# A change to a kernel

A Trainium2 kernel in raw Bass. Each change is traced through the code before it is run; then its result is given, and at the end why.

## The inputs

From the reference program:

~~~python
D_MODEL = 1024
BATCH = 1
SEQ = 1024
DEPTH = 2
N_EVEN = (DEPTH + 1) // 2
N_ODD = DEPTH // 2
NORM_EPS = 1e-6
A_HEADS = 4
A_DK = 128
A_DV = 128
A_WIDTH = A_HEADS * A_DK
A_CHUNK = 32
B_HEADS = 4
B_HD = 128
B_WIDTH = B_HEADS * B_HD
B_DILATIONS = ((128, 1), (512, 4), (2048, 16))
ROPE_THETA = 10000.0
IN_AB_WIDTH = 4 * A_WIDTH + 3 * B_WIDTH
MIX_WIDTH = A_WIDTH + B_WIDTH
C_GROUP = 16
C_GROUPS = D_MODEL // C_GROUP
C_STATE = 64
C_CHUNK = 128
C_MIN_NEG_RE = -1e-4
MEM_LEN = 256
X_HEADS = 4
X_HD = D_MODEL // X_HEADS
D_FF = -(-8 * D_MODEL // (3 * 256)) * 256
kernel_name = "hybrid_hgrn2_dilated_s5_block"
_drawn_inputs = setup_inputs
def setup_inputs(seed: int = 0) -> dict:
    key = jax.random.key(seed)
    ks = jax.random.split(key, 24)
    f32 = jnp.float32
    nrm = lambda k, shape, scale: jax.random.normal(k, shape, f32) * scale
    return {
        "x": nrm(ks[0], (BATCH, SEQ, D_MODEL), 1.0),
        "mem": nrm(ks[1], (BATCH, MEM_LEN, D_MODEL), 1.0),
        "norm_w": 1.0 + nrm(ks[2], (DEPTH, 6, D_MODEL), 0.05),
        "mem_norm_w": 1.0 + nrm(ks[3], (DEPTH, D_MODEL), 0.05),
        "ab_w_in": nrm(ks[4], (N_EVEN, D_MODEL, IN_AB_WIDTH), D_MODEL ** -0.5),
        "ab_w_out": nrm(ks[5], (N_EVEN, MIX_WIDTH, D_MODEL), MIX_WIDTH ** -0.5),
        "hgrn_lb_logits": nrm(ks[6], (DEPTH + 1, A_WIDTH), 0.1),
        "hgrn_out_norm_w": 1.0 + nrm(ks[7], (N_EVEN, A_WIDTH), 0.05),
        "s5_lambda_re": -0.5 + nrm(ks[8], (N_ODD, C_GROUPS, C_STATE), 0.01),
        "s5_lambda_im": np.pi * jnp.arange(C_STATE, dtype=f32) + nrm(ks[9], (N_ODD, C_GROUPS, C_STATE), 0.01),
        "s5_log_dt": jax.random.uniform(ks[10], (N_ODD, C_GROUPS), f32, math.log(1e-3), math.log(1e-1)),
        "s5_b_re": nrm(ks[11], (N_ODD, C_GROUPS, C_STATE, C_GROUP), (2 * C_GROUP) ** -0.5),
        "s5_b_im": nrm(ks[12], (N_ODD, C_GROUPS, C_STATE, C_GROUP), (2 * C_GROUP) ** -0.5),
        "s5_c_re": nrm(ks[13], (N_ODD, C_GROUPS, C_GROUP, C_STATE), 2.0 ** -0.5),
        "s5_c_im": nrm(ks[14], (N_ODD, C_GROUPS, C_GROUP, C_STATE), 2.0 ** -0.5),
        "s5_d": nrm(ks[15], (N_ODD, D_MODEL), 1.0),
        "s5_w_glu": nrm(ks[16], (N_ODD, D_MODEL, 2 * D_MODEL), D_MODEL ** -0.5),
        "xattn_wq": nrm(ks[17], (DEPTH, D_MODEL, D_MODEL), D_MODEL ** -0.5),
        "xattn_wkv": nrm(ks[18], (DEPTH, D_MODEL, 2 * D_MODEL), D_MODEL ** -0.5),
        "xattn_wo": nrm(ks[19], (DEPTH, D_MODEL, D_MODEL), D_MODEL ** -0.5),
        "ffn_w_in": nrm(ks[20], (DEPTH, D_MODEL, 2 * D_FF), D_MODEL ** -0.5),
        "ffn_w_out": nrm(ks[21], (DEPTH, D_FF, D_MODEL), D_FF ** -0.5),
    }
def setup_inputs(seed=0):
    import zlib
    import numpy as np
    out = dict(_drawn_inputs(seed))
    spreads = {}
    factors = {}
    for name, (base, spread) in spreads.items():
        noise = np.random.default_rng([zlib.crc32(name.encode()), seed]).standard_normal(out[name].shape)
        drawn = base * np.exp(spread * noise) if base else spread * noise
        out[name] = __import__('jax').numpy.asarray(drawn.astype(out[name].dtype))
    for name, factor in factors.items():
        out[name] = (out[name] * factor).astype(out[name].dtype)
    return out
~~~

## The kernel

This version passes the check below. Parts that the changes do not touch are left out, as marked.

~~~python
from contextlib import ExitStack, contextmanager
import concourse.bass as bass
import numpy as np
from concourse import mybir
F32 = mybir.dt.float32
F32R = mybir.dt.float32r
ALU = mybir.AluOpType
ACT = mybir.ActivationFunctionType
AX = mybir.AxisListType.X
ds = bass.ds
P = 128
D = 1024
L = 1024
LAYERS = 2
KT = D // P
HALF = 512
MEM = 256
# ... lines 18 to 20 left out
HEADS = 4
# ... lines 22 to 25 left out
X_SCALE = 256 ** -0.5
AW = 512
GR = 64
# ... lines 29 to 41 left out
C_ID = 0
C_CAUSAL = C_ID + P
C_BLK = C_CAUSAL + P
C_SIGN = C_BLK + 4
C_LOGC = C_SIGN + 4
C_COS = C_LOGC + L
C_SIN = C_COS + L
C_FIRST = C_SIN + L
# ... lines 50 to 57 left out
class Counts:
# ... lines 59 to 63 left out
    def at(self, name, k=1):
        return self.c[name].next(k)
# ... lines 66 to 68 left out
    def repeat(self, n, **per):
        with self.eng.Fori(0, n) as i:
            for name, c in self.c.items():
                c.i, c.per, c.base = i, per.get(name, 0), c.n
            yield i
            for name, c in self.c.items():
                assert c.n - c.base == c.per, (name, c.n - c.base, c.per)
                c.i, c.n = None, c.base + c.per * n
def program(nc, t):
    with ExitStack() as ctx:
        def place(name, shape, dt, at):
            return nc.alloc_sbuf_tensor_at(name, shape, dt, offset=BASE + at)
        BASE = (nc.sbuf_base + 31) // 32 * 32
        KB = 1024
# ... lines 83 to 96 left out
        eps = place("eps", [P, 2], F32, 161 * KB + 640)
        lbt = place("lbt", [P, 8 * HEADS], F32, 161 * KB + 704)
        root8 = place("root8", [P, KT], F32, 161 * KB + 832)
        rstd_m = place("rstd_m", [P, MEM], F32, 162 * KB)
# ... lines 101 to 115 left out
        cosr = place("cosr", [P, L], F32, A0 + 20 * KB)
        sinr = place("sinr", [P, L], F32, A0 + 24 * KB)
        logc = place("logc", [P, L], F32, A0 + 28 * KB)
        first = place("first", [P, L], F32, A0 + 32 * KB)
        states = place("states", [P, 8, P], F32, A0 + 36 * KB)
        M0 = A0 + 40 * KB
        ktok = place("ktok", [P, P], F32, M0)
        vtok = place("vtok", [P, 2, P], F32, M0 + 512)
        X0 = M0 + 1536
        causal = place("causal", [P, P], F32, X0)
        scm = place("scm", [P, 2, P], F32, X0 + 512)
        blk = place("blk", [P, 4], F32, X0 + 1536)
        dec = place("dec", [P, NCH], F32, X0 + 1536 + 32)
        hp = place("hp", [P, HEADS, 3], F32, X0 + 1536 + 160)
        cur = place("cur", [P, 3], F32, X0 + 1536 + 224)
        stat = place("stat", [P, 2, 4], F32, X0 + 1536 + 256)
        vblk = acc[:, 0:512].rearrange("p (c v) -> p c v", c=4)
        hid_hi = place("hid_hi", [P, 4, L], F32R, A0)
        hid_lo = place("hid_lo", [P, 4, L], F32R, A0 + 16 * KB)
        gate = place("gate", [P, L], F32, A0 + 32 * KB)
        f_act = place("act", [P, L], F32, A0 + 36 * KB)
        m_hi = place("m_hi", [P, KT, MEM], F32R, A0)
        m_lo = place("m_lo", [P, KT, MEM], F32R, A0 + 8 * KB)
        xq = place("xq", [P, 2, L], F32, A0 + 16 * KB)
        xk = place("xk", [P, 2, MEM], F32, A0 + 24 * KB)
        xv = place("xv", [P, 2, MEM], F32, A0 + 26 * KB)
        xvt = place("xvt", [P, 2, MEM], F32, A0 + 28 * KB)
        xp = place("xp", [P, 2, 2, MEM], F32, A0 + 36 * KB + 64)
        xpT = [place(f"xpT{i}", [P, 2, HALF], F32, A0 + (32, 40)[i] * KB + 64 * i) for i in range(2)]
        xstat = place("xstat", [P, 2, 4, 2], F32, A0 + 36 * KB)
        m_raw = place("m_raw", [P, KT, MEM], F32, A0 + 36 * KB + 64)
        m_sq = place("m_sq", [P, KT, MEM], F32, 96 * KB)
# ... lines 148 to 156 left out
        sv = place("sv", [P, 16, GR], F32, A0 + 1024)
# ... lines 158 to 164 left out
        dt_ = [place(f"dt{i}", [P, SB + 1, P], F32, A0 + 8704 * i) for i in range(2)]
        w15 = [place(f"w15_{i}", [P, P], F32, A0 + 17408 + 512 * i) for i in range(2)]
        kpad = place("kpad", [16, 8, 23 * GC], F32, A0 + 18432)
        tz = [place(f"tz{i}", [P, 8, 2 * P], F32, (A0 + 30208, 152 * KB)[i]) for i in range(2)]
        ar_b = place("ar_b", [P, GR], F32, A0 + 41 * KB)
        sai_b = place("sai_b", [P, 2, GR], F32, A0 + 41 * KB + 256)
        sc1 = place("sc1", [P, 2, GR], F32, A0 + 41 * KB + 768)
        sc2 = place("sc2", [P, 2, GR], F32, A0 + 41 * KB + 1280)
# ... lines 173 to 179 stand in the diff
                 "ao_out s_full s_max p_exp p_sum p_ready t_full t_out bo_full bo_out vt_full vt_out o_sq o_stat "
                 "o_root o_done rope_done s5_in s5_exp s5_mag s5_abs s5_trig s5_made s5_kept  x_sent ops_in ops_out0 ops_out1 x_back u_done u_out0 u_out1 u_in0 u_in1 wt_in0 wt_in1 wr_done dr_done m1_full m1a_out m1b_out x_full x_out pw_in d_in0 d_in1 k_full k_out t_in0 t_in1 yt_full yt_out scan_done y2_full y2_out y_sent0 y_sent1 yT_in0 yT_in1 g_in g_done sg_done glu_done m_hi_done m_ready silu_done hid_done hid_hi_done hid_ready")
        sems = {n: ctx.enter_context(nc.semaphore(n)) for n in names.split()}
        s = type("Sems", (), sems)
        block = ctx.enter_context(nc.Block())
        def nw(layer, which, k):
            c = NW + (layer * 6 + which) * KT + k
            return par[:, c:c + 1]
        con = t["con"]
        xv_d = t["xT"].rearrange("(k p) t -> p k t", p=P)
        mem_d = t["memT"].rearrange("(k p) t -> p k t", p=P)
        out_d = t["out"].rearrange("(k p) t -> p k t", p=P)
        def w_view(name, layer=0):
            return t[name][layer].rearrange("(k p) n -> p k n", p=P)
        def col8(ap, parity):
            return ap[:, parity].rearrange("p (k n) -> p k n", k=KT)
        def col2(ap, parity):
            return ap[:, parity].rearrange("p (k n) -> p k n", k=2)
# ... lines 198 to 225 stand in the diff
                w.skip("w_ready")
            wout = w_view("ab_w_out")
            with w.repeat(KT // 2, w_ready=2) as i:
                for j in range(2):
                    columns(j, wout, i * (2 * P) + j * P)
            for layer in range(LAYERS):
                wq, wkv, wo = w_view("xattn_wq", layer), w_view("xattn_wkv", layer), w_view("xattn_wo", layer)
                with w.repeat(HEADS, w_ready=6) as h:
                    for j in range(2):
                        columns(j, wq, h * MEM + j * P)
                    for j in range(2):
                        columns(j, wkv, h * MEM + j * P)
                    for j in range(2):
                        columns(j, wkv, h * MEM + (D + j * P))
                with w.repeat(KT // 2, w_ready=2) as i:
# ... lines 241 to 252 left out
                with w.repeat(FC // 2, w_ready=12) as i:
# ... lines 254 to 327 left out
            sp.dma_start(out_d, x[:]).then_inc(s.out_done, 16)
            sp.wait_ge(s.out_done, 16)
        @block.scalar
        def _(act):
            w = Counts(act, sems)
            A = nc.scalar.activation
            def split(parity):
                act.wait_ge((s.w_load0, s.w_load1)[parity], w.at(f"w_load{parity}", 16))
                act.wait_ge(s.w_used, w.at("w_used"))
                A(w_hi[:, parity], w_raw[:, parity], ACT.Copy).then_inc(s.w_hi_done, 1)
            def factor(pre):
                if pre:
                    act.wait_ge(s.sq_free, w.at("acc_sum", KT))
                else:
                    act.wait_ge(s.stat_full, w.at("stat_full"))
                    w.skip("acc_sum", KT)
                A(root8[:], wide[1][:, 0:KT], ACT.Sqrt, bias=eps[:, 0:1], scale=1.0 / D).then_inc(s.sqrt_done, 1)
                for lo_, hi_ in ((0, HALF), (HALF, L)):
                    act.wait_ge(s.spread_full, w.at("spread_full"))
                    ins = A(rstd[:, lo_:hi_], wide[0][:, lo_:hi_], ACT.Copy)
                ins.then_inc(s.rstd_done, 1)
            def prenorm(layer, which, k):
                A(h_hi[:, k], x[:, k], ACT.Copy, scale=nw(layer, which, k)).then_inc(s.hi_done, 1)
                act.wait_ge(s.sq_free, w.at("sq_free"))
                A(sq[:, k % 2], x[:, k], ACT.Square).then_inc(s.sq_done, 1)
            def boundary(layer, which, s5=False):
                factor(False)
                for k in range(KT):
                    act.wait_ge(s.x_done, w.at("x_done"))
                    if which is not None:
                        prenorm(layer, which, k)
                    if s5:
                        act.wait_ge(s.sq_free, w.at("sq_free"))
                        A(sq[:, k % 2], x[:, k], ACT.Square).then_inc(s.sq_done, 1)
                if which is not None or s5:
                    factor(True)
# ... lines 364 to 366 left out
            def out_projection():
                with w.repeat(KT // 2, product=2, w_used=2, w_load0=16, w_load1=16, sq_free=2) as i:
                    for j in range(2):
                        act.wait_ge(s.w_used, w.at("product"))
                        act.wait_ge(s.sq_free, w.at("sq_free"))
                        A(sq[:, j], lin[j][:], ACT.Square).then_inc(s.sq_done, 1)
                        A(y[:, ds(i * 2 + j, 1)].rearrange("p k t -> p (k t)"), lin[j][:],
                          ACT.Copy).then_inc(s.lin_free, 1)
                        split(j)
# ... lines 376 to 390 stand in the diff
            A(sv[:, 0], sp_in[:, 2], ACT.Exp).then_inc(s.s5_exp, 1)
            act.wait_ge(s.s5_mag, w.at("s5_mag"))
            A(sv[:, 3], sv[:, 1], ACT.Exp).then_inc(s.s5_abs, 1)
            A(sv[:, 4], sv[:, 2], ACT.Abs).then_inc(s.s5_abs, 1)
# ... lines 395 to 402 stand in the diff
                act.wait_ge(s.w_used, w.at("product"))
                split(0)
                act.wait_ge(s.w_used, w.at("product"))
                split(1)
                act.wait_ge(s.lin_free, w.at("lin_out", 2))
                A(zf[:], zf[:], ACT.Exp, scale=-1.0).then_inc(s.f_exp, 1)
                act.wait_ge(s.w_used, w.at("product"))
                split(0)
                act.wait_ge(s.f_sig, w.at("f_sig"))
                A(ge[:], zf[:], ACT.Ln).then_inc(s.f_log, 1)
                A(gk[:], zf[:], ACT.Copy, scale=-1.0, bias=1.0).then_inc(s.f_kept, 1)
# ... lines 414 to 416 left out
                A(zf[:], gb[:], ACT.Exp, scale=-1.0).then_inc(s.b_neg, 1)
                act.wait_ge(s.w_used, w.at("product"))
                split(1)
                act.wait_ge(s.q_dec, w.at("q_dec"))
                act.wait_ge(s.b_left, w.at("b_left"))
                A(ge[:], ge[:], ACT.Exp).then_inc(s.b_left_exp, 1)
                act.wait_ge(s.lin_free, w.at("lin_out", 2))
                A(gb[:], zg[:], ACT.Exp, scale=-1.0).then_inc(s.g_exp, 1)
                act.wait_ge(s.w_used, w.at("product"))
                split(0)
                w.skip("lin_out", 3)
                w.skip("w_used")
                act.wait_ge(s.w_used, w.at("product", 3))
                split(0)
                split(1)
                def a_out(T):
                    act.wait_ge(s.ao_full, w.at("ao_full"))
                    A(zi[:, T * P:(T + 1) * P], lin[1][:, 0:P], ACT.Copy).then_inc(s.ao_out, 1)
                def b_out(T):
                    act.wait_ge(s.bo_full, w.at("bo_full"))
                    A(y[:, ds(h + HEADS, 1), T * P:(T + 1) * P].rearrange("p k t -> p (k t)"),
                      lin[1][:, HALF:HALF + P], ACT.Copy).then_inc(s.bo_out, 1)
                def tile_out(T):
                    a_out(T)
                    act.wait_ge(s.t_full, w.at("t_full"))
                    A(probT[:, 0:T + 1].rearrange("p k q -> p (k q)"), wide[1][:, 0:(T + 1) * P],
                      ACT.Copy).then_inc(s.t_out, 1)
                    b_out(T)
                act.wait_ge(s.vt_full, w.at("vt_full"))
                A(vtok_b[:].rearrange("p k d -> p (k d)"), wide[1][:], ACT.Copy).then_inc(s.vt_out, 1)
                for T in range(KT):
                    W = (T + 1) * P
                    act.wait_ge(s.s_max, w.at("s_max"))
# ... lines 450 to 454 left out
                act.wait_ge(s.ao_out, w.at("ao_out", 8))
                A(ge[:], zi[:], ACT.Square).then_inc(s.o_sq, 1)
                act.wait_ge(s.o_stat, w.at("o_stat"))
                A(ge[:], wide[0][:], ACT.Sqrt, bias=eps[:, 0:1], scale=1.0 / P).then_inc(s.o_root, 1)
            act.wait_ge(s.o_done, w.at("o_done", HEADS))
            act.dma_start(x[:], xv_d).then_inc(s.x_in, 16)
            act.wait_ge(s.bo_out, w.at("bo_out", KT * HEADS))
# ... lines 462 to 464 left out
            for layer in range(LAYERS):
                act.dma_start(m_raw[:], mem_d).then_inc(s.mem_in, 16)
                act.wait_ge(s.mem_in, w.at("mem_in", 16))
                for k in range(KT):
                    c = MNW + layer * KT + k
                    A(m_hi[:, k], m_raw[:, k], ACT.Copy, scale=par[:, c:c + 1]).then_inc(s.m_hi_done, 1)
                with w.repeat(HEADS, product=6, w_used=6, w_load0=48, w_load1=48, vt_full=1, s_max=4, t_full=4,
                              bo_full=4) as h:
                    for j in range(6):
                        act.wait_ge(s.w_used, w.at("product"))
                        split(j % 2)
                    act.wait_ge(s.vt_full, w.at("vt_full"))
                    A(xvt[:].rearrange("p k d -> p (k d)"), wide[0][:, 0:HALF], ACT.Copy).then_inc(s.vt_out, 1)
                    def softmax(p):
                        act.wait_ge(s.s_max, w.at("s_max"))
                        for i in range(2):
                            c = (p % 2) * HALF + i * MEM
                            ins = A(xp[:, p % 2, i], wide[0][:, c:c + MEM], ACT.Exp, bias=xstat[:, p % 2, 1, i:i + 1],
                                    scale=X_SCALE, accum_out=xstat[:, p % 2, 2, i:i + 1])
                        ins.then_inc(s.p_exp, 1)
                    def transposed(p):
                        act.wait_ge(s.t_full, w.at("t_full"))
                        A(xpT[p // 2][:, :, (p % 2) * MEM:(p % 2 + 1) * MEM],
                          wide[1][:, (p % 2) * HALF:(p % 2 + 1) * HALF].rearrange("p (k q) -> p k q", k=2),
                          ACT.Copy).then_inc(s.t_out, 1)
                    def output(half):
                        for j in range(2):
                            act.wait_ge(s.bo_full, w.at("bo_full"))
                            A(y[:, ds(h * 2 + j, 1), half * HALF:(half + 1) * HALF].rearrange("p k t -> p (k t)"),
                              lin[half][:, j * HALF:(j + 1) * HALF], ACT.Copy).then_inc(s.bo_out, 1)
# ... lines 495 to 504 left out
                act.wait_ge(s.bo_out, w.at("bo_out", 4 * HEADS))
# ... lines 506 to 508 left out
                def up(c):
                    for j in range(2):
                        act.wait_ge(s.w_used, w.at("product"))
                        split(0)
                        act.wait_ge(s.lin_free, w.at("lin_out"))
                        A(f_act[:], gate[:], ACT.Silu).then_inc(s.silu_done, 1)
                        act.wait_ge(s.w_used, w.at("product"))
# ... lines 516 to 519 left out
                def down(c, last):
                    for j in range(2):
                        act.wait_ge(s.w_used, w.at("product"))
                        if not last:
                            split(j)
                        if c == FC - 1:
                            for n in range(4 * j, 4 * j + 4):
                                act.wait_ge(s.out_free, w.at("sum_out"))
                                act.wait_ge(s.sq_free, w.at("sq_free"))
                                A(sq[:, n % 2], y[:, n], ACT.Square).then_inc(s.sq_done, 1)
# ... lines 530 to 549 left out
                A(kpad[:, :, 0:7 * GC], ident[0:16, 0:112].unsqueeze(1).to_broadcast([16, 8, 112]), ACT.Copy,
                  scale=0.0)
# ... lines 552 to 582 left out
                with w.repeat(KT // 2, product=4, w_used=4, w_load0=32, w_load1=32, glu_done=2, sq_free=2) as i:
                    for b in range(2):
                        act.wait_ge(s.w_used, w.at("product"))
                        split(0)
                        act.wait_ge(s.w_used, w.at("product"))
# ... lines 588 to 591 left out
                        A(sq[:, b], y[:, ds(i * 2 + b, 1)].rearrange("p k t -> p (k t)"),
                          ACT.Square).then_inc(s.sq_done, 1)
# ... lines 594 to 596 left out
        def _(dve):
# ... lines 598 to 602 left out
            def split(parity):
                dve.wait_ge(s.w_hi_done, w.at("w_hi_done"))
                V.tensor_tensor(w_lo[:, parity], w_raw[:, parity], w_hi[:, parity].bitcast(F32),
                                ALU.subtract).then_inc(s.w_ready, 1)
            def factor():
                dve.wait_ge(s.sqrt_done, w.at("sqrt_done"))
                step(V.reciprocal(root8[:], root8[:]))
                for a in (0, 4):
                    V.tensor_tensor(acc[:, a * P:(a + 4) * P].rearrange("p (t n) -> p t n", n=P),
                                    ident[:].unsqueeze(1).to_broadcast([P, 4, P]),
                                    root8[:, a:a + 4].unsqueeze(2).to_broadcast([P, 4, P]), ALU.mult).then_inc(s.diag_done, 1)
            def low(src, k, scale=None):
                dve.wait_ge(s.hi_done, w.at("hi_done"))
                if scale is None:
                    V.tensor_tensor(h_lo[:, k], src[:, k], h_hi[:, k].bitcast(F32), ALU.subtract).then_inc(s.h_ready, 1)
                else:
                    V.scalar_tensor_tensor(h_lo[:, k], src[:, k], scale, h_hi[:, k].bitcast(F32), ALU.mult,
                                           ALU.subtract).then_inc(s.h_ready, 1)
            def natural(ap):
                return ap.rearrange("p (s j) -> p j s", s=SB)
            def boundary(layer, post, nlayer, pre, blocked=False):
                factor()
                w.skip("rstd_done")
                for k in range(KT):
# ... lines 627 to 630 left out
                    V.scalar_tensor_tensor(xk_, tk, nw(layer, post, k), xk_, ALU.mult,
                                           ALU.add).then_inc(s.x_done, 1)
                    if pre is not None and k:
                        low(x, k - 1, nw(nlayer, pre, k - 1))
                w.skip("x_done", KT)
                if pre is not None:
                    low(x, KT - 1, nw(nlayer, pre, KT - 1))
                    factor()
                    dve.wait_ge(s.rstd_done, w.at("rstd_done"))
            def split_y():
                for k in range(KT):
                    low(y, k)
            def out_projection():
                with w.repeat(KT // 2, w_hi_done=2):
                    for j in range(2):
                        split(j)
                w.skip("lin_out", KT)
                w.skip("product", KT)
            V.memset(ones[:], 1.0)
            V.memset(eps[:, 1:2], float(np.pi / 2))
            V.memset(eps[:, 0:1], EPS).then_inc(s.setup, 1)
            dve.wait_ge(s.par_in, w.at("par_in", 32))
            lg = par[:, LBL:LBL + 3 * HEADS]
            step(V.tensor_tensor(lbt[:, 0:4], lg[:, 0:4], lg[:, 4:8], ALU.max))
# ... lines 655 to 668 stand in the diff
            step(V.reciprocal(lbt[:, 20:24], lbt[:, 16:20]))
            step(V.tensor_tensor(hp[:, :, 0], lbt[:, 4:8], lbt[:, 20:24], ALU.mult))
            step(V.tensor_scalar(hp[:, :, 1], hp[:, :, 0], -1.0, 1.0, ALU.mult, ALU.add))
            step(V.tensor_copy(hp[:, :, 2], par[:, ONW:ONW + HEADS]))
            dve.wait_ge(s.s5_in, w.at("s5_in", 32))
            dve.wait_ge(s.s5_exp, w.at("s5_exp"))
            step(V.tensor_scalar(sv[:, 7], sp_in[:, 0], -1e-4, None, ALU.min))
            V.tensor_tensor(sv[:, 1], sv[:, 0], sv[:, 7], ALU.mult)
            step(V.tensor_tensor(sv[:, 2], sv[:, 0], sp_in[:, 1], ALU.mult))
            step(V.tensor_scalar(sv[:, 12], sv[:, 2], 1.0 / TWO_PI, None, ALU.mult))
            step(V.tensor_scalar(sv[:, 12], sv[:, 12], ROUND, None, ALU.add))
            step(V.tensor_scalar(sv[:, 12], sv[:, 12], -ROUND, None, ALU.add))
            for part in TURN:
                step(V.scalar_tensor_tensor(sv[:, 2], sv[:, 12], -part, sv[:, 2], ALU.mult, ALU.add))
            V.tensor_scalar(sv[:, 2], sv[:, 2], PI_IN, -PI_IN, ALU.min, ALU.max).then_inc(s.s5_mag, 1)
            dve.wait_ge(s.s5_trig, w.at("s5_trig", 2))
            step(V.tensor_tensor(sv[:, 8], sv[:, 3], sv[:, 6], ALU.mult))
            step(V.tensor_tensor(sv[:, 13], sv[:, 3], sv[:, 5], ALU.mult))
            step(V.tensor_scalar(sv[:, 9], sv[:, 13], sgn[:, 0:1], None, ALU.mult))
            step(V.tensor_scalar(sv[:, 14], sv[:, 8], -1.0, None, ALU.add))
            step(V.tensor_tensor(sv[:, 0], sv[:, 7], sv[:, 7], ALU.mult))
            step(V.tensor_tensor(sv[:, 1], sp_in[:, 1], sp_in[:, 1], ALU.mult))
            step(V.tensor_tensor(sv[:, 0], sv[:, 0], sv[:, 1], ALU.add))
            step(V.reciprocal(sv[:, 0], sv[:, 0]))
            step(V.tensor_tensor(sv[:, 1], sv[:, 14], sv[:, 7], ALU.mult))
            step(V.tensor_tensor(sv[:, 2], sv[:, 13], sp_in[:, 1], ALU.mult))
            step(V.tensor_tensor(sv[:, 1], sv[:, 1], sv[:, 2], ALU.add))
            step(V.tensor_tensor(sv[:, 10], sv[:, 1], sv[:, 0], ALU.mult))
            step(V.tensor_tensor(sv[:, 1], sv[:, 13], sv[:, 7], ALU.mult))
            step(V.tensor_tensor(sv[:, 2], sv[:, 14], sp_in[:, 1], ALU.mult))
# ... lines 699 to 710 stand in the diff
                dve.wait_ge(s.w_used, w.at("product"))
                V.tensor_tensor(zq[:], lin[0][:], rstd[:], ALU.mult).then_inc(s.lin_free, 1)
                split(0)
                dve.wait_ge(s.w_used, w.at("product"))
                V.tensor_tensor(zf[:], lin[1][:], rstd[:], ALU.mult).then_inc(s.lin_free, 1)
                split(1)
                dve.wait_ge(s.f_exp, w.at("f_exp"))
                step(V.tensor_scalar(zf[:], zf[:], 1.0, None, ALU.add))
                step(V.reciprocal(zf[:], zf[:]))
                V.tensor_scalar(zf[:], zf[:], cur[:, 1:2], cur[:, 0:1], ALU.mult, ALU.add).then_inc(s.f_sig, 1)
                dve.wait_ge(s.w_used, w.at("product"))
                V.tensor_tensor(zi[:], lin[0][:], rstd[:], ALU.mult).then_inc(s.lin_free, 1)
                split(0)
                dve.wait_ge(s.f_log, w.at("f_log"))
                V.tensor_tensor_scan(gb[:], first[:], ge[:], 0.0, ALU.mult, ALU.add).then_inc(s.b_scan, 1)
                dve.wait_ge(s.b_exp, w.at("b_exp"))
                V.tensor_copy(dec[:], ge[:].rearrange("p (c t) -> p c t", t=CH)[:, :, CH - 1])
                V.tensor_tensor(zq[:], zq[:], ge[:], ALU.mult).then_inc(s.q_dec, 1)
                dve.wait_ge(s.w_used, w.at("product"))
                V.tensor_tensor(zg[:], lin[1][:], rstd[:], ALU.mult).then_inc(s.lin_free, 1)
                split(1)
                for j, dst in ((0, bq), (1, bk)):
                    dve.wait_ge(s.w_used, w.at("product"))
                    V.tensor_tensor(dst[:], lin[j][:], cosr[:], ALU.mult)
                    V.tensor_tensor(prob[0:64, 0], lin[j][64:128, :], sinr[64:128, :], ALU.mult)
                    V.tensor_tensor(prob[64:128, 0], lin[j][0:64, :], sinr[0:64, :], ALU.mult).then_inc(s.lin_free, 1)
                    dve.wait_ge(s.lin_free, w.at("lin_out", (5, 1)[j]))
                    V.tensor_tensor(dst[:], dst[:], prob[:, 0], ALU.add).then_inc(s.rope_done, 1)
                    dve.wait_ge(s.rope_done, w.at("rope_done"))
                    if j == 0:
                        split(0)
                dve.sem_inc(s.w_ready, 1)
                dve.wait_ge(s.w_used, w.at("product"))
                V.tensor_tensor(prob[:, 1], lin[0][:], rstd[:], ALU.mult).then_inc(s.lin_free, 1)
                dve.wait_ge(s.lin_free, w.at("lin_out"))
# ... lines 746 to 749 left out
                for T in range(KT):
# ... lines 751 to 759 left out
                    V.tensor_copy(ktok[:], lin[0][:, 2 * P:3 * P]).then_inc(s.a1_out, 1)
                    step(V.tensor_tensor_reduce(prob[:, T % 2, 0:W], wide[0][:, 0:W], logc[:, L - W:L], 1.0, -3e38,
                                                ALU.add, ALU.max, stat[:, T % 2, 0:1]))
                    V.tensor_scalar(stat[:, T % 2, 1:2], stat[:, T % 2, 0:1], -B_SCALE, None, ALU.mult).then_inc(s.s_max, 1)
                    dve.wait_ge(s.ctr_full, w.at("ctr_full"))
                    for c in range(4):
# ... lines 766 to 770 left out
                        else:
                            ins.then_inc(s.st_done, 1)
                            dve.wait_ge(s.st_done, w.at("st_done"))
                    dve.wait_ge(s.p_exp, w.at("p_exp"))
                    V.reciprocal(stat[:, T % 2, 3:4], stat[:, T % 2, 2:3]).then_inc(s.p_sum, 1)
                dve.wait_ge(s.ao_full, w.at("ao_full", 2))
                dve.wait_ge(s.o_root, w.at("o_root"))
# ... lines 778 to 784 left out
            dve.wait_ge(s.bo_out, w.at("bo_out", KT * HEADS))
            split_y()
            out_projection()
            dve.wait_ge(s.x_in, w.at("x_in", 16))
            boundary(0, 1, 0, 2)
            for layer in range(LAYERS):
# ... lines 791 to 795 left out
                with w.repeat(HEADS, product=6, w_hi_done=6, s_full=4, p_exp=4, v_step=4):
                    for j in range(6):
                        dve.wait_ge(s.w_used, w.at("product"))
                        if j < 2:
                            V.tensor_tensor(xq[:, j], lin[j][:], rstd[:], ALU.mult).then_inc(s.lin_free, 1)
                        else:
                            V.tensor_tensor((xk, xv)[j // 4][:, j % 2], lin[j % 2][:, 0:MEM], rstd_m[:],
                                            ALU.mult).then_inc(s.lin_free, 1)
                        split(j % 2)
                    def largest(p):
# ... lines 806 to 809 left out
                        V.tensor_scalar(xstat[:, p % 2, 1], xstat[:, p % 2, 0], -X_SCALE, None,
                                        ALU.mult).then_inc(s.s_max, 1)
                    largest(0)
                    largest(1)
                    for p in range(4):
                        dve.wait_ge(s.p_exp, w.at("p_exp"))
                        V.reciprocal(xstat[:, p % 2, 3], xstat[:, p % 2, 2]).then_inc(s.p_sum, 1)
# ... lines 817 to 819 left out
                dve.wait_ge(s.bo_out, w.at("bo_out", 4 * HEADS))
# ... lines 821 to 823 left out
                def up(c):
                    for j in range(2):
                        dve.wait_ge(s.w_used, w.at("product"))
                        V.tensor_tensor(gate[:], lin[0][:], rstd[:], ALU.mult).then_inc(s.lin_free, 1)
                        w.skip("lin_out")
                        split(0)
                        dve.wait_ge(s.w_used, w.at("product"))
                        dve.wait_ge(s.silu_done, w.at("silu_done"))
                        V.tensor_tensor(gate[:], lin[1][:], rstd[:], ALU.mult).then_inc(s.lin_free, 1)
                        dve.wait_ge(s.lin_free, w.at("lin_out"))
# ... lines 834 to 838 left out
                def down(c, last):
                    for j in range(2):
                        for n in range(4 * j, 4 * j + 4):
                            if n % 4 == 3:
                                dve.wait_ge(s.w_used, w.at("product"))
                            else:
                                dve.wait_ge(s.out_full, w.at("out_full"))
# ... lines 846 to 862 left out
                dve.wait_ge(s.rstd_done, w.at("rstd_done"))
# ... lines 864 to 916 left out
                with w.repeat(KT // 2, w_hi_done=4, sg_done=2, glu_done=2, product=4) as i:
                    for b in range(2):
                        dve.wait_ge(s.w_used, w.at("product"))
                        split(0)
                        dve.wait_ge(s.w_used, w.at("product"))
# ... lines 922 to 925 left out
                        dve.sem_inc(s.lin_free, 2)
# ... lines 927 to 930 left out
        def _(pool):
            w = Counts(pool, sems)
            G = nc.gpsimd
            def sum_squares():
                for k in range(KT):
                    pool.wait_ge(s.sq_done, w.at("sq_done"))
# ... lines 937 to 941 left out
            def boundary(pre=True):
                pool.wait_ge(s.rstd_done, w.at("rstd_done"))
# ... lines 944 to 948 left out
                if pre:
                    pool.wait_ge(s.rstd_done, w.at("rstd_done"))
# ... lines 951 to 955 left out
            def operators():
                pool.wait_ge(s.h_ready, w.at("h_ready", 5 * KT))
                pool.dma_start(t["x_d"].rearrange("(k p) t -> p k t", p=P), x[:]).then_inc(s.x_sent, 16)
                pool.wait_ge(s.x_sent, w.at("x_sent", 16))
                pool.dma_start(pc[:], t["pc_d"]).then_inc(s.ops_in, 16)
# ... lines 961 to 1018 left out
            with w.repeat(HEADS, b_neg=1, q_dec=1, b_left_exp=1, p_sum=8):
                pool.wait_ge(s.b_neg, w.at("b_neg"))
                G.tensor_tensor(zf[:], zf[:], gk[:], ALU.mult).then_inc(s.k_inv, 1)
                pool.wait_ge(s.q_dec, w.at("q_dec"))
# ... lines 1023 to 1026 left out
                G.tensor_tensor(gk[:], gk[:], ge[:], ALU.mult).then_inc(s.k_end, 1)
                for T in range(KT):
                    W = (T + 1) * P
                    pool.wait_ge(s.p_sum, w.at("p_sum"))
                    G.tensor_tensor(prob[:, T % 2, 0:W], prob[:, T % 2, 0:W],
                                    stat[:, T % 2, 3:4].to_broadcast([P, W]), ALU.mult).then_inc(s.p_ready, 1)
            sum_squares()
            boundary()
            for layer in range(LAYERS):
                with w.repeat(HEADS, p_sum=4):
                    for p in range(4):
                        pool.wait_ge(s.p_sum, w.at("p_sum"))
                        G.tensor_tensor(xp[:, p % 2], xp[:, p % 2], xstat[:, p % 2, 3].unsqueeze(2).to_broadcast([P, 2, MEM]),
                                        ALU.mult).then_inc(s.p_ready, 1)
# ... lines 1041 to 1072 left out
        def _(pe):
            w = Counts(pe, sems)
            MM = nc.tensor.matmul
            for sem in (s.w_used, s.w_ready, s.lin_free, s.out_free, s.sq_free, s.x_out, s.y2_out):
# ... lines 1077 to 1083 left out
            def linear(parity, a_h, a_l, spans=TOK, used=1, ahead=None):
                pe.wait_ge(s.w_ready, w.at("w_split"))
                pe.wait_ge(s.lin_free, w.at("lin_free"))
# ... lines 1087 to 1091 left out
                ins.then_inc(s.w_used, used)
# ... lines 1093 to 1097 left out
            def spread():
                for lo_, hi_ in TOK:
                    pe.wait_ge(s.diag_done, w.at("diag_done"))
                    MM(wide[0][:, lo_:hi_], ones[:], acc[:, lo_:hi_], start=True, stop=True).then_inc(s.spread_full, 1)
            def post_norm():
                pe.wait_ge(s.sq_free, w.at("acc_sum", KT))
                token_sums(acc, True, True).then_inc(s.stat_full, 1)
                w.skip("sq_done", KT)
                spread()
            def pre_sums(k):
                pe.wait_ge(s.sq_done, w.at("sq_done"))
                token_sums(sq[:, k % 2], k == 0, k == KT - 1).then_inc(s.sq_free, 1)
                w.skip("acc_sum")
            def arriving(k):
                pe.wait_ge(s.h_ready, w.at("h_ready"))
            def arriving_normed(k):
                pre_sums(k)
                arriving(k)
            def spread_midway(k):
                if k == KT // 2:
                    spread()
            def first_pair():
                linear(0, h_hi, h_lo, ahead=arriving_normed)
                linear(1, h_hi, h_lo, ahead=spread_midway)
            def out_projection():
                linear(0, h_hi, h_lo, ahead=arriving)
                linear(1, h_hi, h_lo)
                with w.repeat(KT // 2 - 1, w_split=2, lin_free=2):
                    for j in range(2):
                        linear(j, h_hi, h_lo)
                w.skip("lin_out", KT)
                post_norm()
            pe.wait_ge(s.sq_done, w.at("sq_done"))
            for k in range(KT):
# ... lines 1132 to 1144 stand in the diff
                pe.wait_ge(s.k_inv, w.at("k_inv"))
                pe.wait_ge(s.k_end, w.at("k_end"))
                pe.wait_ge(s.rope_done, w.at("rope_done", 2))
                def a_tile(T):
                    c = slice(T * P, (T + 1) * P)
                    MM(lin[0][:, 0:P], zf[:, c], zq[:, c], start=True, stop=True)
                    nc.tensor.transpose(lin[0][:, P:2 * P], zi[:, c], ident[:])
                    nc.tensor.transpose(lin[0][:, 2 * P:3 * P], gk[:, c], ident[:]).then_inc(s.a1_full, 1)
                def b_scores(T):
                    if T:
                        pe.wait_ge(s.s_max, w.at("s_max"))
# ... lines 1156 to 1160 left out
                def a_output(T):
                    pe.wait_ge(s.st_done, w.at("st_done"))
                    if T:
                        pe.wait_ge(s.ao_out, w.at("ao_out"))
# ... lines 1165 to 1170 left out
                def b_output(T):
                    pe.wait_ge(s.t_out, w.at("t_out"))
                    if T:
                        pe.wait_ge(s.bo_out, w.at("bo_out"))
# ... lines 1175 to 1177 left out
                def b_transposes(T):
                    pe.wait_ge(s.p_ready, w.at("p_ready"))
                    if T == 0:
                        pe.wait_ge(s.vt_out, w.at("vt_out"))
# ... lines 1182 to 1184 left out
                for T in range(KT + 1):
# ... lines 1186 to 1195 left out
                    if T < KT:
                        pe.wait_ge(s.a1_out, w.at("a1_out"))
                        MM(lin[0][:, HALF:L], ktok[:], vblk.rearrange("p c v -> p (c v)"), start=True,
                           stop=True).then_inc(s.ctr_full, 1)
                    if T:
                        b_output(T - 1)
                pe.wait_ge(s.s_max, w.at("s_max"))
                pe.wait_ge(s.o_sq, w.at("o_sq"))
                for lo_, hi_ in TOK:
                    ins = MM(wide[0][:, lo_:hi_], ones[:], ge[:, lo_:hi_], start=True, stop=True)
                ins.then_inc(s.o_stat, 1)
# ... lines 1207 to 1212 stand in the diff
                    if first:
                        first_pair()
                    for j in range(6):
                        if j == 2:
                            pe.wait_ge(s.m_ready, KT * (layer + 1))
                        if j < 2:
                            if not first:
                                linear(j, h_hi, h_lo)
                        else:
                            linear(j % 2, m_hi, m_lo, ((0, MEM),))
                    pe.wait_ge(s.lin_free, w.at("lin_out", 6))
# ... lines 1224 to 1228 left out
                    pe.wait_ge(s.vt_out, w.at("vt_out"))
                    def scores(p):
                        if p >= 2:
                            pe.wait_ge(s.p_exp, w.at("p_exp"))
                        for i in range(2):
                            c, q = (p % 2) * HALF + i * MEM, 2 * p + i
                            for j in range(2):
                                ins = MM(wide[0][:, c:c + MEM], xq[:, j, q * P:(q + 1) * P], xk[:, j], start=j == 0, stop=j == 1)
                        ins.then_inc(s.s_full, 1)
                    def transposes(p):
                        pe.wait_ge(s.p_ready, w.at("p_ready"))
# ... lines 1240 to 1244 left out
                    def output(half):
                        pe.wait_ge(s.t_out, w.at("t_out", 2))
# ... lines 1247 to 1261 left out
                    pe.wait_ge(s.bo_out, w.at("bo_out", 4))
# ... lines 1263 to 1273 left out
                def down(c):
                    pe.wait_ge(s.hid_ready, w.at("hid_ready", 2))
                    for j in range(2):
                        pe.wait_ge(s.w_ready, w.at("w_split"))
                        for n in range(4):
# ... lines 1279 to 1284 left out
                            ins.then_inc(s.w_used if n == 3 else s.out_full, 1)
# ... lines 1286 to 1377 left out
def constants():
# ... lines 1379 to 1389 left out
    c[:, C_COS:C_COS + L] = np.tile(np.cos(ang), (2, 1))
# ... lines 1391 to 1423 left out
~~~

## The check

Each version is built for the chip and then run in the instruction-level simulator with its race detector on. The run must end, and the outputs must be finite and agree with the reference within bounds. A version can fail by a data race, a semaphore race, a deadlock, NaN or inf, wrong values, a read of memory that it has not written, or a refusal by the build. The simulator fills memory that was never written with NaN and refuses most reads of bytes that still belong to an earlier tile.

## Change 1, to the kernel above

~~~diff
--- before.py
+++ after.py
@@ -173,7 +173,7 @@
         bank = [ctx.enter_context(nc.psum_tensor(f"bank{i}", [P, 1024], F32)) for i in range(4)]
         lin = bank[0:2]
         wide = bank[2:4]
-        names = ("par_in x_in con_in mem_in out_done w_load0 w_load1 w_hi_done w_ready w_used lin_free out_full "
+        names = ("par_in x_in con_in0 con_in1 mem_in out_done w_load0 w_load1 w_hi_done w_ready w_used lin_free out_full "
                  "out_free setup lb_max lb_exp sq_done sq_free stat_full sqrt_done diag_done spread_full tmp_done rstd_m_done rstd_done x_done hi_done "
                  "h_ready v_step g_step f_exp f_sig f_kept f_log b_scan b_exp q_dec b_neg y_zero "
                  "k_inv b_left b_left_exp k_end g_exp a1_full a1_out ctr_full st_done ao_full "
@@ -198,28 +198,18 @@
         @block.sync
         def _(sp):
             w = Counts(sp, sems)
-            sp.dma_start(x[:], xv_d).then_inc(s.x_in, 16)
             sp.dma_start(par[:], t["par"]).then_inc(s.par_in, 16)
             sp.dma_start(ident[:], con[:, C_ID:C_ID + P]).then_inc(s.par_in, 16)
-            sp.dma_start(m_raw[:], mem_d).then_inc(s.mem_in, 16)
             sp.dma_start(sp_in[:].rearrange("p a g -> p (a g)"), t["s5_small"]).then_inc(s.s5_in, 16)
             sp.dma_start(sgn[:], con[:, C_SIGN:C_SIGN + 2]).then_inc(s.s5_in, 16)
+            sp.dma_start(m_raw[:], mem_d).then_inc(s.mem_in, 16)
+            sp.dma_start(x[:], xv_d).then_inc(s.x_in, 16)
             def load(parity, dst, src):
                 sp.wait_ge(s.w_ready, w.at("w_ready"))
                 sp.dma_start(dst, src).then_inc((s.w_load0, s.w_load1)[parity], 16)
             def columns(parity, src, n0):
                 load(parity, col8(w_raw, parity), src[:, :, ds(n0, P)])
             win = w_view("ab_w_in")
-            sp.wait_ge(s.rstd_done, w.at("rstd_done"))
-            sp.wait_ge(s.s5_made, w.at("s5_made"))
-            sp.dma_start(t["pc_d"], sv[:, 8:12]).then_inc(s.s5_kept, 16)
-            sp.wait_ge(s.s5_kept, 16)
-            sp.dma_start(cosr[:], con[:, C_COS:C_COS + L]).then_inc(s.con_in, 16)
-            sp.dma_start(sinr[:], con[:, C_SIN:C_SIN + L]).then_inc(s.con_in, 16)
-            sp.dma_start(logc[:], con[:, C_LOGC:C_LOGC + L]).then_inc(s.con_in, 16)
-            sp.dma_start(first[:], con[:, C_FIRST:C_FIRST + L]).then_inc(s.con_in, 16)
-            sp.dma_start(causal[:], con[:, C_CAUSAL:C_CAUSAL + P]).then_inc(s.con_in, 16)
-            sp.dma_start(blk[:], con[:, C_BLK:C_BLK + 4]).then_inc(s.con_in, 16)
             with w.repeat(HEADS, w_ready=8) as h:
                 for j in range(7):
                     columns(j % 2, win, h * P + j * AW)
@@ -376,15 +366,6 @@
                 w.skip("lin_out", KT)
             act.wait_ge(s.setup, w.at("setup"))
             act.wait_ge(s.par_in, w.at("par_in", 32))
-            act.wait_ge(s.mem_in, w.at("mem_in", 16))
-            A(m_sq[:], m_raw[:], ACT.Square).then_inc(s.sq_done, 1)
-            act.wait_ge(s.sq_done, w.at("sq_done"))
-            act.wait_ge(s.x_in, w.at("x_in", 16))
-            for k in range(KT):
-                prenorm(0, 0, k)
-            act.wait_ge(s.stat_full, w.at("stat_full"))
-            A(rstd_m[:], lin[1][:, 0:MEM], ACT.Sqrt, bias=eps[:, 0:1], scale=1.0 / D).then_inc(s.sqrt_done, 1)
-            factor(True)
             act.wait_ge(s.lb_max, w.at("lb_max"))
             A(lbt[:, 4:16], lbt[:, 4:16], ACT.Exp).then_inc(s.lb_exp, 1)
             act.wait_ge(s.s5_in, w.at("s5_in", 32))
@@ -395,8 +376,25 @@
             act.wait_ge(s.s5_abs, w.at("s5_abs", 2))
             A(sv[:, 5], sv[:, 2], ACT.Sin).then_inc(s.s5_trig, 1)
             A(sv[:, 6], sv[:, 4], ACT.Sin, scale=-1.0, bias=eps[:, 1:2]).then_inc(s.s5_trig, 1)
+            act.wait_ge(s.s5_made, w.at("s5_made"))
+            act.dma_start(t["pc_d"], sv[:, 8:12]).then_inc(s.s5_kept, 16)
+            act.wait_ge(s.mem_in, w.at("mem_in", 16))
+            A(m_sq[:], m_raw[:], ACT.Square).then_inc(s.sq_done, 1)
+            act.wait_ge(s.sq_done, w.at("sq_done"))
             split(0)
             split(1)
+            act.dma_start(cosr[:], con[:, C_COS:C_COS + L]).then_inc(s.con_in0, 16)
+            act.dma_start(sinr[:], con[:, C_SIN:C_SIN + L]).then_inc(s.con_in0, 16)
+            act.dma_start(logc[:], con[:, C_LOGC:C_LOGC + L]).then_inc(s.con_in0, 16)
+            act.wait_ge(s.x_in, w.at("x_in", 16))
+            for k in range(KT):
+                prenorm(0, 0, k)
+            act.wait_ge(s.stat_full, w.at("stat_full"))
+            A(rstd_m[:], lin[1][:, 0:MEM], ACT.Sqrt, bias=eps[:, 0:1], scale=1.0 / D).then_inc(s.sqrt_done, 1)
+            factor(True)
+            act.dma_start(first[:], con[:, C_FIRST:C_FIRST + L]).then_inc(s.con_in1, 16)
+            act.dma_start(causal[:], con[:, C_CAUSAL:C_CAUSAL + P]).then_inc(s.con_in1, 16)
+            act.dma_start(blk[:], con[:, C_BLK:C_BLK + 4]).then_inc(s.con_in1, 16)
             with w.repeat(HEADS, product=8, w_used=8, w_load0=64, w_load1=48, lin_out=7, f_sig=1, f_kept=1, b_scan=1,
                           q_dec=1, b_left=1, vt_full=1, s_max=8, t_full=8, ao_full=8, bo_full=8,
                           ao_out=8, o_stat=1) as h:
@@ -655,14 +653,6 @@
             step(V.tensor_tensor(lbt[:, 0:4], lbt[:, 0:4], lg[:, 8:12], ALU.max))
             V.tensor_tensor(lbt[:, 4:16].rearrange("p (r h) -> p r h", r=3), lg.rearrange("p (r h) -> p r h", r=3),
                             lbt[:, 0:4].unsqueeze(1).to_broadcast([P, 3, 4]), ALU.subtract).then_inc(s.lb_max, 1)
-            dve.wait_ge(s.x_in, w.at("x_in", 16))
-            for k in range(KT):
-                low(x, k, nw(0, 0, k))
-            dve.wait_ge(s.sqrt_done, w.at("sqrt_done"))
-            V.reciprocal(rstd_m[:], rstd_m[:]).then_inc(s.rstd_m_done, 1)
-            dve.wait_ge(s.rstd_m_done, w.at("rstd_m_done"))
-            factor()
-            dve.wait_ge(s.rstd_done, w.at("rstd_done"))
             dve.wait_ge(s.lb_exp, w.at("lb_exp"))
             step(V.tensor_tensor(lbt[:, 16:20], lbt[:, 4:8], lbt[:, 8:12], ALU.add))
             step(V.tensor_tensor(lbt[:, 16:20], lbt[:, 16:20], lbt[:, 12:16], ALU.add))
@@ -699,12 +689,22 @@
             step(V.tensor_tensor(sv[:, 1], sv[:, 1], sv[:, 2], ALU.subtract))
             step(V.tensor_tensor(sv[:, 1], sv[:, 1], sv[:, 0], ALU.mult))
             V.tensor_scalar(sv[:, 11], sv[:, 1], sgn[:, 0:1], None, ALU.mult).then_inc(s.s5_made, 1)
-            dve.wait_ge(s.con_in, w.at("con_in", 96))
+            split(0)
+            split(1)
+            dve.wait_ge(s.x_in, w.at("x_in", 16))
+            for k in range(KT):
+                low(x, k, nw(0, 0, k))
+            dve.wait_ge(s.sqrt_done, w.at("sqrt_done"))
+            V.reciprocal(rstd_m[:], rstd_m[:]).then_inc(s.rstd_m_done, 1)
+            dve.wait_ge(s.rstd_m_done, w.at("rstd_m_done"))
+            factor()
+            dve.wait_ge(s.rstd_done, w.at("rstd_done"))
+            dve.wait_ge(s.con_in0, w.at("con_in0", 48))
             V.tensor_tensor(cosr[:], cosr[:], rstd[:], ALU.mult)
             V.tensor_tensor(sinr[:], sinr[:], rstd[:], ALU.mult)
+            dve.wait_ge(s.con_in1, w.at("con_in1", 48))
+            dve.wait_ge(s.s5_kept, w.at("s5_kept", 16))
             step(V.memset(scm[:], 0.0))
-            split(0)
-            split(1)
             with w.repeat(HEADS, product=8, w_hi_done=7, v_step=7 + 4 * KT, f_exp=1, f_log=1, b_exp=1, g_exp=1, a1_full=8,
                           ctr_full=8, s_full=8, p_exp=8, ao_full=8, o_root=1, st_done=8, rope_done=2, lin_out=7, o_done=1) as h:
                 step(V.tensor_copy(cur[:], hp[:, ds(h, 1)].rearrange("p a b -> p (a b)")))
@@ -1132,13 +1132,10 @@
                 ins = MM(lin[1][:, 0:MEM], ones[:], m_sq[:, k], start=k == 0, stop=k == KT - 1)
             ins.then_inc(s.stat_full, 1)
             pe.wait_ge(s.par_in, w.at("par_in", 32))
-            for k in range(KT):
-                pre_sums(k)
-            spread()
-            pe.wait_ge(s.h_ready, w.at("h_ready", KT))
-            with w.repeat(HEADS, w_split=8, lin_free=7, lin_out=7, q_dec=1, k_inv=1, k_end=1, rope_done=2, vt_out=1,
-                          a1_out=8, s_max=8, st_done=8, ao_out=8, bo_out=8, t_out=8, p_ready=8, o_sq=1, o_root=0):
-                for j in range(7):
+            def mixer_turn(first):
+                if first:
+                    first_pair()
+                for j in range(2 if first else 0, 7):
                     linear(j % 2, h_hi, h_lo, used=2 if j == 6 else 1)
                 pe.wait_ge(s.lin_free, w.at("lin_out", 7))
                 pe.wait_ge(s.q_dec, w.at("q_dec"))
@@ -1207,6 +1204,10 @@
                 w.skip("w_split")
                 pe.wait_ge(s.ao_out, w.at("ao_out"))
                 pe.wait_ge(s.bo_out, w.at("bo_out"))
+            mixer_turn(True)
+            with w.repeat(HEADS - 1, w_split=8, lin_free=7, lin_out=7, q_dec=1, k_inv=1, k_end=1, rope_done=2, vt_out=1,
+                          a1_out=8, s_max=8, st_done=8, ao_out=8, bo_out=8, t_out=8, p_ready=8, o_sq=1, o_root=0):
+                mixer_turn(False)
             out_projection()
             for layer in range(LAYERS):
                 def attention_turn(first):
~~~

### Trace

1. The diff, in order.
- `names`: `con_in` is split into `con_in0` and `con_in1`.
- SP: the loads are reordered to `par`, `ident`, `sp_in`, `sgn`, `m_raw`, `x`. The `rstd_done` and `s5_made` waits, the `pc_d` store and the six constant loads leave.
- ACT, first part: the `m_sq`, `prenorm`, `rstd_m` and `factor(True)` block leaves the place before `lb_max`.
- ACT, second part: after the Sin calls come the `s5_made` wait, the `pc_d` store, `m_sq`, both splits, three constant loads on `con_in0`, the norm block, and three loads on `con_in1`.
- DVE, first part: the `x_in`, `low`, `sqrt_done`, `rstd_m`, `factor`, `rstd_done` block leaves the place before `lb_exp`.
- DVE, second part: that block returns after `s5_made`, behind the splits. Waits become `con_in0` 48, `con_in1` 48 and `s5_kept` 16.
- PE: `pre_sums`, `spread` and the `h_ready` wait leave. `mixer_turn(True)` runs `first_pair()`, and the repeat runs `HEADS - 1` turns.

2. `con_in` counts. `con_in0` gets `cosr`, `sinr` and `logc`, 3 × 16 = 48. `con_in1` gets `first`, `causal` and `blk`, also 48. Each wait takes the full total of its group, so no partial count is relied on. Both names are in `names`. `s5_kept` gets 16 from one store, and DVE waits 16. These counts close.

3. Removed waits on ACT. `lb_exp` now comes before `mem_in` and `x_in`. It reads `lbt[:, 4:16]` after `lb_max`, which DVE produces after `par_in` 32. The s5 chain runs `s5_in`, `s5_exp`, `s5_mag`, `s5_abs`, `s5_trig`, `s5_made`. DVE supplies `s5_mag` after `s5_exp`, and `s5_made` after two `s5_trig`. Neither engine waits on a norm result within it, so no cycle appears there.

4. Constants against live bytes. With KB = 1024, `sv` starts at A0+1024 and holds 16 × 64 × 4 = 4096 bytes, ending at A0+5120. `cosr` starts at A0+20480, so it misses `sv`. `first` covers A0+32768 to A0+36864. `m_raw` starts at A0+36·1024+64 = A0+36928, so `first` ends 64 bytes below it. `causal` starts at X0 = A0+40·1024+1536 = A0+42496, and `blk` at A0+44032. Both are inside `m_raw`, which spans 8 × 256 × 4 = 8192 bytes, to A0+45120. Their loads are issued by ACT after it waited for `m_sq`'s `sq_done`, so the only printed read of `m_raw` in the prologue is over. That suspicion closes.

5. The same range has other tenants. `hp = place("hp", [P, HEADS, 3], F32, X0 + 1536 + 160)` starts at A0+44192 and holds 4 × 3 × 4 = 48 bytes, to A0+44240. This lies inside `m_raw`: 44192 − 36928 = 7264 bytes, word 1816, so `m_raw[:, 7, 24:36]`. Is every write of `hp` still after the load and the Square? It was before the change, because DVE executed `dve.wait_ge(s.sqrt_done, ...)` in the block ahead of `lb_exp`. That first `sqrt_done` comes from ACT's `rstd_m` Sqrt, which follows `m_sq`'s completed read of `m_raw`.

6. The new DVE order before `hp`: `setup` memsets, `par_in` 32, max steps, `lb_max`, `lb_exp`, the sums and reciprocal of `lbt`, then
`step(V.tensor_tensor(hp[:, :, 0], lbt[:, 4:8], lbt[:, 20:24], ALU.mult))`, followed by `hp[:, :, 1]` and `hp[:, :, 2]`. ACT increments `lb_exp` after only `setup`, `par_in` and `lb_max`. None of these carries `mem_in`, since `act.wait_ge(s.mem_in, ...)` stands after `s5_made`. A `step` advances DVE's own semaphore and says nothing about the memory load.

7. Could issue order on SP supply the edge? `m_raw` is issued fifth, after `par`, `ident`, `sp_in` and `sgn`, with no wait between them. The `par_in` count covers only the first two. The Trainium skill's DMA page states that completion is not FIFO per issuing engine and that the completion semaphore is the ordering a kernel author has. Even that rule aside, the 1 MiB `m_raw` transfer starts later than the one DVE waits on. So the DMA write of `m_raw` and DVE's writes of `hp` touch the same 48 bytes per partition with nothing ordering them. The Square's read of `m_raw` is also unordered with those writes: it follows `s5_made`, hence reads after `hp` was written.

8. Values under that order. If the load lands after `hp`, `cur` is later copied from memory activations instead of gates. If it lands first, Square sees gate values in k = 7. Either consequence is wrong data behind the race.

9. Other prologue scratch. `cur` at A0+44256 and `stat` at A0+44288 are also inside `m_raw`, but `cur` is first written in the head loop, after DVE's `sqrt_done` and `rstd_done`. `scm` at A0+43008 is zeroed after the same waits. Those stay ordered.

10. PE first pair. `linear(0, ..., ahead=arriving_normed)` consumes `sq_done` and `h_ready` once for each k. `linear(1, ...)` writes `lin[1]`, while ACT still has to read `lin[1][:, 0:MEM]` for `rstd_m` after eight `prenorm` calls. `spread_midway` waits `diag_done` only at k = 4, after columns of k = 0 to 3 have gone in. Whether the `lin_free` credit closes this depends on lines 1077 to 1083, which are left out. It remains a possible second conflict. The counts for `mixer_turn(True)` are 2 + 5 = 7 linears, matching the old loop.

11. Weighing. The `hp` against `m_raw` overlap rests on printed offsets and a removed wait, and it exists on every schedule since no semaphore path joins the two. It occurs near the start of the run, before any output value could be compared. The `lin[1]` question comes later and is uncertain. The forecast is a data race on the bytes of `hp`.

Verdict before the run: it fails with a data race (chance of passing: 4 in 100).

### Result

The version failed with a data race.

~~~text
RaceCondition: Single-core race (core 0)
WRITE(hp_90) without proper synchronization with prior op WRITE(m_raw_107) that updates mem_in to 16, but this WRITE only waited on mem_in >= 0. The prior op is SDMA packets on HWDGE queue of SP (qSPDynamicHW) engines 0,1,2,3,4,5,6,7,8,9,10,11,12,13,14,15 (#4 on engine 0).
Prior Instruction I-148 :  SP DMACopy out=[dt.float32@m_raw_107_set:[[2048, 128], [256, 8], [1, 256]]] in=[dt.float32@memT_set:[[256, 128], [32768, 8], [1, 256]]] queue=qSPDynamicHW mode=Copy oob_is_err=True cce_op=AluOpType.bypass single_packet=False ant_dge_precooked=True  update:S[mem_in]+=16
Current Instruction I-2494 : DVE TensorTensor wait:S[v_step]>=5 out=[dt.float32@hp_90_set:[[12, 128], [3, 4]]] in=[dt.float32@lbt_62_set+4:[[32, 128], [1, 4]], dt.float32@lbt_62_set+20:[[32, 128], [1, 4]]] op=AluOpType.mult  update:S[v_step]++1
~~~

## Trying a fix

Steps 5 to 7 found it: I-2494 writes `hp`, waiting only on `v_step`, beside I-148's `m_raw` load (`mem_in` 16). Moving `hp` behind `sqrt_done` restores the edge without a cycle through `s5_made`. Step 10's `lin[1]` lost its edge too; waiting on `rstd_m_done` supplies it.

~~~diff
--- before.py
+++ after.py
@@ -658,7 +658,4 @@
             step(V.tensor_tensor(lbt[:, 16:20], lbt[:, 16:20], lbt[:, 12:16], ALU.add))
             step(V.reciprocal(lbt[:, 20:24], lbt[:, 16:20]))
-            step(V.tensor_tensor(hp[:, :, 0], lbt[:, 4:8], lbt[:, 20:24], ALU.mult))
-            step(V.tensor_scalar(hp[:, :, 1], hp[:, :, 0], -1.0, 1.0, ALU.mult, ALU.add))
-            step(V.tensor_copy(hp[:, :, 2], par[:, ONW:ONW + HEADS]))
             dve.wait_ge(s.s5_in, w.at("s5_in", 32))
             dve.wait_ge(s.s5_exp, w.at("s5_exp"))
@@ -700,4 +697,7 @@
             factor()
             dve.wait_ge(s.rstd_done, w.at("rstd_done"))
+            step(V.tensor_tensor(hp[:, :, 0], lbt[:, 4:8], lbt[:, 20:24], ALU.mult))
+            step(V.tensor_scalar(hp[:, :, 1], hp[:, :, 0], -1.0, 1.0, ALU.mult, ALU.add))
+            step(V.tensor_copy(hp[:, :, 2], par[:, ONW:ONW + HEADS]))
             dve.wait_ge(s.con_in0, w.at("con_in0", 48))
             V.tensor_tensor(cosr[:], cosr[:], rstd[:], ALU.mult)
@@ -1135,5 +1135,7 @@
             def mixer_turn(first):
                 if first:
-                    first_pair()
+                    linear(0, h_hi, h_lo, ahead=arriving_normed)
+                    pe.wait_ge(s.rstd_m_done, 1)
+                    linear(1, h_hi, h_lo, ahead=spread_midway)
                 for j in range(2 if first else 0, 7):
                     linear(j % 2, h_hi, h_lo, used=2 if j == 6 else 1)
~~~

DVE writes `hp` after `sqrt_done`, which ACT raises after the Square of `m_raw`, and before the head loop reads it. PE writes `lin[1]` again only after the `rstd_m` Sqrt has read it; `linear(0)` has by then released every `prenorm`, so the new wait closes no cycle. The `v_step` total is unchanged. What remains is scratch or counts in left-out lines. Chance of passing: 77 in 100.

The patched version passed the check.

The run confirms that `hp` written behind `sqrt_done` passes; the patched version was not run on a chip. It cures the fault and keeps the reordered prologue. It gives up the early `hp` arithmetic and adds a PE wait before the first `linear(1)`. The wait before `linear(1)` was not tested alone. That "`lin[1]` lost its edge too" is partly a guess at left-out lines of `linear`. A wait on `sqrt_done` would do there; `rstd_m_done` adds the reciprocal.

## Why change 1 failed

The rule is that a write over bytes which a DMA fills must be ordered against that DMA: it comes after the DMA is known complete, here by its full completion count, or it is complete before the DMA is issued. Here the load was issued early with no wait on DVE, so only the first order was open. The Trainium skill's DMA page agrees that the full completion count is what shows that the data has landed. Before the change, DVE's `dve.wait_ge(s.sqrt_done, ...)` gave that path, through `stat_full`, the Square and ACT's own `mem_in` wait.

A chip would be exposed too: if the load lands late, the gates are overwritten; if early, the Square reads gate values.

The trace in hindsight. The forecast was right. Steps 5 and 6 decided it: the 48 shared bytes, the lost `sqrt_done` edge and the missing `mem_in` wait.

Step 7 has one false claim: the Square's read "is also unordered with those writes". DVE completes the `hp` steps before `s5_made`, which ACT awaits, so that read is ordered after them. It is the load that has no order against them.

Step 10 rested partly on the left-out lines around `lin_free`. The failing run stopped at `hp` and did not settle it. The patched version has PE wait on `rstd_m_done` before `linear(1)`, so the Sqrt has read `lin[1]` by then; its pass does not show whether the wait was needed.

To carry over. When a block of waits moves later in a prologue, list every buffer placed over a DMA destination and check that each write formerly behind those waits still has a path from that load's completion, or else is complete before the load is issued.
